# A change to a kernel

A Trainium2 kernel in raw Bass for eight cores. Each change is traced through the code before it is run; then its result is given, and at the end why.

## The inputs

From the reference program:

~~~python
D_MODEL = 2048
BATCH = 1
SEQ = 512
DEPTH = 1
D_A = D_MODEL // 2
D_B = D_MODEL // 2
A_HEADS = 8
A_EXPAND = D_A // A_HEADS
A_DV = D_A // A_HEADS
A_CHUNK = 64
B_HEADS = 16
B_KV_HEADS = 4
B_GROUP = B_HEADS // B_KV_HEADS
B_HEAD_DIM = D_B // B_HEADS
KV_DIM = B_KV_HEADS * B_HEAD_DIM
CMP_BLOCK = 32
CMP_STRIDE = 16
CMP_HIDDEN = 256
SLC_BLOCK = 64
SLC_TOP_N = 16
SLC_WEIGHTS = (1.0, 2.0, 2.0, 2.0, 1.0)
WINDOW = 512
Q_BLOCK = 128
ROPE_THETA = 500000.0
ROPE_DIM = B_HEAD_DIM // 4
D_FF = ((8 * D_MODEL // 3 + 255) // 256) * 256
EPS = 1e-6
NEG_INF = -1e30
FORCE_BONUS = 1e4
IN_SPLITS = (D_A, D_A, D_A, D_A, D_B, KV_DIM, KV_DIM, KV_DIM, KV_DIM, KV_DIM, KV_DIM, 3 * B_HEADS, D_MODEL, D_MODEL)
IN_COLS = 4 * D_A + D_B + 6 * KV_DIM + 3 * B_HEADS + 2 * D_MODEL
kernel_name = "hgrn2_nsa_parallel_hybrid_block"
_drawn_inputs = setup_inputs
def setup_inputs(seed: int = 0) -> dict:
    key = jax.random.key(seed)
    ks = jax.random.split(key, 32)
    L = DEPTH
    def nrm(k, shape, scale):
        return jax.random.normal(k, shape, jnp.float32) * scale
    def gain(k, shape):
        return 1.0 + 0.1 * jax.random.normal(k, shape, jnp.float32)
    flat = CMP_BLOCK * B_HEAD_DIM
    return {
        "x": nrm(ks[0], (BATCH, SEQ, D_MODEL), 1.0),
        "pre_mix_g": gain(ks[1], (L, D_MODEL)),
        "w_in": nrm(ks[2], (L, D_MODEL, IN_COLS), D_MODEL ** -0.5),
        "lb_table": nrm(ks[3], (L + 1, D_A), 0.5),
        "a_norm_g": gain(ks[4], (L, D_A)),
        "cmp_pe_k": nrm(ks[5], (L, CMP_BLOCK, B_HEAD_DIM), 0.1),
        "cmp_w1_k": nrm(ks[6], (L, flat, CMP_HIDDEN), flat ** -0.5),
        "cmp_b1_k": nrm(ks[7], (L, CMP_HIDDEN), 0.01),
        "cmp_w2_k": nrm(ks[8], (L, CMP_HIDDEN, B_HEAD_DIM), CMP_HIDDEN ** -0.5),
        "cmp_b2_k": nrm(ks[9], (L, B_HEAD_DIM), 0.01),
        "cmp_pe_v": nrm(ks[10], (L, CMP_BLOCK, B_HEAD_DIM), 0.1),
        "cmp_w1_v": nrm(ks[11], (L, flat, CMP_HIDDEN), flat ** -0.5),
        "cmp_b1_v": nrm(ks[12], (L, CMP_HIDDEN), 0.01),
        "cmp_w2_v": nrm(ks[13], (L, CMP_HIDDEN, B_HEAD_DIM), CMP_HIDDEN ** -0.5),
        "cmp_b2_v": nrm(ks[14], (L, B_HEAD_DIM), 0.01),
        "w_proj_a": nrm(ks[15], (L, D_A, D_MODEL), D_A ** -0.5),
        "w_proj_b": nrm(ks[16], (L, D_B, D_MODEL), D_B ** -0.5),
        "w_out": nrm(ks[17], (L, D_MODEL, D_MODEL), D_MODEL ** -0.5),
        "post_mix_g": gain(ks[18], (L, D_MODEL)),
        "pre_ffn_g": gain(ks[19], (L, D_MODEL)),
        "w_gate": nrm(ks[20], (L, D_MODEL, D_FF), D_MODEL ** -0.5),
        "w_up": nrm(ks[21], (L, D_MODEL, D_FF), D_MODEL ** -0.5),
        "w_down": nrm(ks[22], (L, D_FF, D_MODEL), D_FF ** -0.5),
        "post_ffn_g": gain(ks[23], (L, D_MODEL)),
    }
def setup_inputs(seed=0):
    import zlib
    import numpy as np
    out = dict(_drawn_inputs(seed))
    spreads = {}
    factors = {'cmp_pe_k': 8.0, 'cmp_b1_k': 64.0, 'cmp_b2_k': 200.0, 'cmp_b1_v': 8.0, 'cmp_b2_v': 8.0}
    for name, (base, spread) in spreads.items():
        noise = np.random.default_rng([zlib.crc32(name.encode()), seed]).standard_normal(out[name].shape)
        drawn = base * np.exp(spread * noise) if base else spread * noise
        out[name] = __import__('jax').numpy.asarray(drawn.astype(out[name].dtype))
    for name, factor in factors.items():
        out[name] = (out[name] * factor).astype(out[name].dtype)
    return out
~~~

## The kernel

This version passes the check below. Parts that the changes do not touch are left out, as marked.

~~~python
from contextlib import ExitStack
import numpy as np
import concourse.bass as bass
from concourse import mybir
F32 = mybir.dt.float32
F32R = mybir.dt.float32r
BF16 = mybir.dt.bfloat16
U32 = mybir.dt.uint32
ALU = mybir.AluOpType
ACT = mybir.ActivationFunctionType
AX = mybir.AxisListType
CORES = 8
P = 128
T = 512
OWN = T // CORES
PAST = T - OWN
D = 2048
DT = D // P
FF = 5632
FT = FF // P
FB = FF // 512
NT = T // P
HEADS = 8
KV = 4
DH = 64
PAIRS = 8
NC = 32
CB = 31
LEVELS = 7
EPS = 1e-6
NEG = -1e30
KB = 1024
UNIT = 1024
SPLIT_RING = 4
LEAD = SPLIT_RING - 1
RAW_BASE = 12 - SPLIT_RING
RAW_MORE = 23
Z_AT = 129.8125
DIRECT_EVERY = 8
ROUNDS = (
# ... lines 41 to 48 left out
ROUND_NAMES = [r[0] for r in ROUNDS]
FILLERS = ["pb0", "pb1", "pb2", "pb3"]
OWN_BANK = {b: 4 - (n + 1) % 2 for n, b in enumerate(FILLERS)}
OWN_BLOCKS = [b for r in ROUNDS for b in r[1] if b[:2] != "w1"] + FILLERS
LATE = ["pa0", "pa1", "pa2", "pa3"]
NEXT_X = ((2,), (3,), (4, 5), (6,), (7,))
FEATURE = ("C", "F0", "F1", "K")
def n_units(name):
    if name[:2] in ("w1", "pa", "pb"):
        return 4
    return FT // 2 if name[0] == "d" else 8
def weight_stream():
    stream, rest = [], []
# ... lines 62 to 75 left out
STREAM = weight_stream()
AT = {s: u for u, s in enumerate(STREAM)}
FIRST_LATE = AT["I1", 7] + 1
DIRECT = [u >= FIRST_LATE and (u - FIRST_LATE) % DIRECT_EVERY == 2 for u in range(len(STREAM))]
SPLIT_UNITS = [u for u in range(len(STREAM)) if not DIRECT[u]]
SPLIT_NO = {u: n for n, u in enumerate(SPLIT_UNITS)}
def turn_places():
    places = {}
    for n, b in enumerate(OWN_BLOCKS):
        end = AT[b, n_units(b) - 1]
        after = [s for s in STREAM[end + 1:] if s[0] in ROUND_NAMES]
        if b[:2] == "qb":
            places[after[1][0], after[1][1], 0] = b
        elif after:
            places[after[0][0], after[0][1], 1] = b
        else:
            places[(OWN_BLOCKS + LATE)[n + 1], 2, 0] = b
    return places
TURN_AT = turn_places()
TURN_LAG, VALUE_LAG = 2, 4
STEPS = 2 * PAIRS
LOGITS_FIRST = ("ma0", "ma1", "ma2", "ma3", "mb0", "mb1")
PARTS = ["wg", "cmp0", "cmp1", "k0", "q", "k1", "k2", "k3"]
SPLIT_AT = {("V", 4): "k0", ("V", 5): "q", ("V", 6): "k1", ("I0", 0): "k2", ("I0", 2): "k3"}
SPREAD_AT = [("o0", q, 0) for q in (4, 5, 6, 7)] + [("g3", q, 0) for q in (4, 5, 6, 7)]
LAST_SCORE, LAST_VALUE = ("I0", 7), ("I1", 1)
LAST_OWN_X = ("mb3", 7)
V_PRE, V_PREF, V_AN, V_L0, V_L1, V_B1K, V_B1V, V_N = 0, 16, 32, 40, 48, 56, 58, 60
K_ID, K_SUM, K_ROT, K_LEV, K_CM, K_C01, K_QC, K_QS, K_CC, K_SC, K_M01, K_N = (
    0, 128, 256, 384, 832, 864, 896, 904, 912, 944, 976, 980)
def step_of(name, q, s):
    if name in ("I0", "I1"):
        return 16 * int(name[1]) + 2 * q + s
    return None
def hybrid_block(nc, w, x_t, x_own, w_gate, vecs, consts, mask, rope_k, pe, w2, b2, g_post, g_postf, out):
    with ExitStack() as ctx:
        def sem(name):
            return ctx.enter_context(nc.semaphore(name))
        base = 16512
        def at(name, shape, dt, kb):
            return nc.alloc_sbuf_tensor_at(name, shape, dt, offset=base + int(kb * KB))
        slot_at = [4 * (SPLIT_RING + r) for r in range(RAW_BASE)] + [48 + 4 * r for r in range(18)] + [121, Z_AT + 44, Z_AT + 48, Z_AT + 68, Z_AT + 74]
        raw = [at(f"w_raw{r}", [P, UNIT], F32, kb) for r, kb in enumerate(slot_at)]
        low = [at(f"w_lo{r}", [P, UNIT], F32R, kb) for r, kb in enumerate(slot_at)]
        whi = [at(f"w_hi{r}", [P, UNIT], F32R, 4 * r) for r in range(SPLIT_RING)]
        XH = at("x_hi", [P, DT, T], F32R, 48)
        XL = at("x_lo", [P, DT, T], F32R, 80)
        XO = at("own_x_parts", [P, DT, P], F32R, 112)
        small_at = [120 * KB]
        def small(name, shape, dt=F32):
            size = int(np.prod(shape[1:])) * (2 if dt == BF16 else 4)
            t = nc.alloc_sbuf_tensor_at(name, shape, dt, offset=base + small_at[0])
            small_at[0] += -(-size // 32) * 32
            assert small_at[0] <= int(Z_AT * KB)
            return t
# ... lines 131 to 148 left out
        KC = small("k_cmp", [DH, KV, NC])
        VC = small("v_cmp", [NC, KV, DH])
# ... lines 151 to 162 left out
        sum_halves = con[:, K_SUM:K_SUM + OWN]
        def z(name, shape, dt, kb):
            return at(name, shape, dt, Z_AT + kb)
        XS = z("x_in", [P, DT, T], F32, 28)
        SS = z("square_sum_x", [P, T], F32, 62)
        SSO = z("square_sum_own", [P, P], F32, 64)
        RSTD = z("rstd_x", [P, T], F32, 60)
        RD = z("rstd_diagonal", [P, NT, P], F32, 66)
# ... lines 171 to 173 left out
        GL = z("gate_logits", [P, 2, 48], F32, 6)
        ob = [z(f"own_out{i}", [P, T], F32, 8 + 2 * i) for i in range(2)]
        SM = z("merge_gates", [P, 2, 4, 4, OWN], F32, 0)
        QA = z("q_a", [P, HEADS, OWN], F32, 62)
        SGA = z("silu_g", [P, HEADS, OWN], F32, 64)
        QT = z("queries", [P, 2 * PAIRS, OWN], F32, 68)
        RT = z("rope_tmp", [P, 4, 8, 8], F32, 76)
        pe2 = z("pe2", [P, 2, 16], F32, 76)
        w2s = z("w2s", [P, 2, 2, DH], F32, 76.5)
        KD = [z("cmp_in_k", [P, KV, T + 2], F32, 28), z("cmp_in_v", [P, KV, T + 2], F32, 36.25)]
        RF = [z("cmp_blocks_k", [P, 16, KV, CB], F32, 44.5), z("cmp_blocks_v", [P, 16, KV, CB], F32, 12)]
        RL = [z("cmp_lo_k", [P, 16, KV, CB], F32R, 44.5), z("cmp_lo_v", [P, 16, KV, CB], F32R, 12)]
        RH = [z("cmp_hi_k", [P, 16, KV, CB], F32R, 52.25), z("cmp_hi_v", [P, 16, KV, CB], F32R, 19.75)]
        CH = z("cmp_hidden_by_block", [KV * CB, 2 * P], F32, 70)
        HG = z("cmp_hidden", [P, 2, KV * CB], F32, 66)
        cmpo = [z("cmp_out_k", [DH, KV, NC], F32, 67), z("cmp_out_v", [DH, KV, NC], F32, 67.5)]
        FS = z("forget", [P, 4, T], F32, 0)
        FK = z("k_rest", [P, 2, T], F32, 28)
        FG = z("decay_rest", [P, PAST + 1], F32, 32)
        LP = z("prefix", [P, HEADS, OWN], F32, 34)
        KF = z("k_own", [P, HEADS, OWN], F32, 36)
        LX = z("suffix", [P, HEADS, OWN], F32, 38)
        QD = z("q_decayed", [P, 2, T // 2], F32, 40)
        KX = z("k_decayed", [P, 2, T], F32, 28)
        EQ = z("decay_q", [P, T // 2], F32, 32)
        EK = z("decay_k", [P, T // 2], F32, 33)
        EB = z("decay_all", [P, HEADS, OWN], F32, 42)
        KDT = z("k_rest_by_token", [P, HEADS, NT, P], F32, 12)
        ATT = z("att", [P, HEADS, OWN], F32, 72)
        IT = z("in_by_token", [P, 2, NT, T], F32, 28)
        ST = z("state", [P, HEADS, P], F32, 52)
        OSQ = z("o_sq", [P, T], F32, 60)
        OD = z("o_rstd_diagonal", [P, 4, P], F32, 18)
        OAF = z("oa", [P, HEADS, OWN], F32, 16)
        OAS = z("oa_parts", [P, HEADS, P], F32R, 52)
        kcs = z("rope_k", [P, 2, T], F32, 52)
        Kb = z("keys", [P, KV, T], F32, 44)
        QH = [z("q_hi_first", [P, PAIRS, OWN], F32R, 76), z("q_hi_second", [P, PAIRS, OWN], F32R, 6)]
        QL = z("q_lo", [P, 2 * PAIRS, OWN], F32R, 68)
        KH = z("keys_hi", [P, T], F32R, 4)
        KS = [z("keys_hi_over_lo", [P, KV, T], F32R, 28), z("keys_lo_over_hi", [P, KV, T], F32R, 44)]
        Vb = z("values", [P, NT, 2, KV, DH], F32, 52)
        PB = [z(f"probs{i}", [P, T], F32, 36 + 2 * i) for i in range(3)]
        PT = [z("probs_t0", [P, NT, P], F32, 42), z("probs_t1", [P, NT, P], F32, 60)]
        PC = z("probs_cmp", [P, PAIRS, NC], F32, 40)
        PCT = z("probs_cmp_t", [NC, PAIRS, P], F32, 72)
        OBF = z("ob", [P, PAIRS, OWN], F32, 66)
        OBS = z("ob_parts", [P, PAIRS, P], F32R, 56)
        YB = z("gated_b", [P, 4, 4, OWN], F32, 12)
        MF = z("merged", [P, 2, 4, OWN], F32, 16)
        MS = z("merged_parts", [P, DT, P], F32R, 20)
        XR = z("x_own", [OWN, D], F32, 28)
        GP = z("g_post", [OWN, D], F32, 36)
        H = z("h", [OWN, D], F32, 56)
        GPF = z("g_postf", [OWN, D], F32, 0)
        XF = z("h_parts", [P, DT, P], F32R, 64)
        HGF = z("h_gained", [P, 2, 4, OWN], F32, 28)
        HS = z("hidden_parts", [P, FT, P], F32R, 12)
        og = [ob[0], ob[1]]
        ou = [z(f"up_out{i}", [P, T], F32, 36 + 2 * i) for i in range(2)]
        SL = z("silu", [P, 2, 4 * OWN], F32, 40)
        HF = z("hidden", [P, 2, 4 * OWN], F32, 42)
        junk = z("junk", [OWN, T], F32, 54)
        Y = z("y", [OWN, D], F32, 36)
        ps = ctx.enter_context(nc.psum_tensor("ps", [P, 8, T], F32))
        x_in = [sem(f"x_in{i}") for i in range(8)]
        landed = [sem(f"unit_landed{r}") for r in range(RAW_BASE)] + x_in
# ... lines 241 to 243 left out
        hi_ready, lo_ready, unit_done, bank_done = sem("hi_ready"), sem("lo_ready"), sem("unit_done"), sem("bank_done")
# ... lines 245 to 274 left out
                             "hg_ready", "h_hi_ready", "h_lo_ready", "rh_half", "rh_ready"))
        gate_out, up_out, gate_turned, up_turned, silu_done, hid_ready, hid_hi, hid_lo = (sem(n) for n in (
            "gate_out", "up_out", "gate_turned", "up_turned", "silu_done", "hid_ready", "hid_hi_ready", "hid_lo_ready"))
        d_out, d_summed, d_sq, d_gained, y_ready, stored = (sem(n) for n in (
            "d_out", "d_summed", "d_sq", "d_gained", "y_ready", "stored"))
        block = ctx.enter_context(nc.Block())
        slot_of, before, use_of = [], [], []
        last, uses = {}, {}
        ring = list(range(RAW_BASE))
        freed = {AT["I1", q]: [RAW_BASE + q, RAW_BASE + 8 + q] for q in range(8)}
        for reader, slots in ((LAST_OWN_X, (16, 17)), (LAST_SCORE, (18, 19, 20, 21)), (LAST_VALUE, (22,))):
            freed[AT[reader]] = [RAW_BASE + r for r in slots] + freed.get(AT[reader], [])
        freed_by = {r: reader for reader, slots in freed.items() for r in slots}
        added = 0
        for u in range(len(STREAM)):
            slots = freed.pop(u - RAW_BASE - added, [])
            ring = slots + ring
            added += len(slots)
            if u == AT["g0", 0]:
                ring.remove(RAW_BASE + 21)
            r = ring.pop(0)
            ring.append(r)
            slot_of.append(r)
            before.append(last.get(r))
            uses[r] = uses.get(r, 1 if RAW_BASE <= r < RAW_BASE + 10 else 0) + 1
            use_of.append(uses[r])
            last[r] = u
        def wait_split(engine, u):
            engine.wait_ge(lo_ready, SPLIT_NO[u] + 1)
        def col(v, k):
            return vec[:, v + k:v + k + 1]
        def flat(t):
            return t.rearrange("p a b -> p (a b)")
        def halves(t, wid):
            v = flat(t[:]).rearrange("p (b h w) -> p b h w", h=2, w=wid)
            return v[:, :, 0, :], v[:, :, 1, :]
        def by_block(t, wid):
            return t.rearrange("p (b w) -> p b w", w=wid)
        def tiles8(t):
            return t.rearrange("p (a b) -> p a b", a=8)
        def tiles4(t):
            return t.rearrange("p (a b) -> p a b", a=4)
        @block.sync
        def _(sp):
            def load(u):
                r = slot_of[u]
                if before[u] is not None:
                    sp.wait_ge(unit_done, before[u] + 1)
                elif r >= RAW_BASE:
                    sp.wait_ge(unit_done, freed_by[r] + 1)
                sp.dma_start(raw[r][:], w[u]).then_inc(landed[r], 16)
            sp.dma_start(vec[:], vecs).then_inc(vec_in, 16)
            for u, (name, q) in enumerate(STREAM):
                if u < 8:
                    sp.dma_start(XS[:, 2 * u:2 * u + 2, :], x_t[2 * u:2 * u + 2].rearrange("k p t -> p k t")).then_inc(x_in[u], 16)
                load(u)
                if u == 8:
                    sp.dma_start(con[:], consts).then_inc(con_in, 16)
                    sp.dma_start(wgf[:], w_gate).then_inc(wg_in, 16)
                if (name, q) == ("C", 7):
                    sp.dma_start(mask_in[:], mask).then_inc(mask_in_s, 16)
            for c in range(4):
                sp.wait_ge(y_ready, c + 1)
                sp.dma_start(out[:, c * T:(c + 1) * T], Y[:, c * T:(c + 1) * T]).then_inc(stored, 16)
            sp.wait_ge(stored, 64)
        @block.gpsimd
        def _(pool):
            pool.dma_start(pe2[:], pe).then_inc(cmp_in, 16)
            pool.dma_start(w2s[:], w2).then_inc(cmp_in, 16)
            pool.dma_start(b2s[:], b2).then_inc(cmp_in, 16)
            def add_squares(g):
                if g <= 2:
                    pool.tensor_tensor(XS[:, 2 * g:2 * g + 2, :], XS[:, 2 * g:2 * g + 2, :], XS[:, 2 * g:2 * g + 2, :], ALU.mult)
                    pool.drain()
                else:
                    pool.wait_ge(sq_done, g - 2)
                if not g:
                    return
                o = pool.tensor_tensor(XS[:, 0:2, :], XS[:, 0:2, :], XS[:, 2 * g:2 * g + 2, :], ALU.add)
                if g == 3:
                    o.then_inc(half_summed, 1)
                else:
                    pool.drain()
            for g in range(8):
                k = slice(2 * g, 2 * g + 2)
                pool.wait_ge(x_lo, 2 * g + 2)
                pool.tensor_copy(XO[:, k, 0:OWN], XH[:, k, PAST:T])
                pool.tensor_copy(XO[:, k, OWN:P], XL[:, k, PAST:T]).then_inc(xo_ready, 1)
                if g <= 2:
                    add_squares(g)
                if g == 4:
                    add_squares(3)
            pool.wait_ge(kd_ready, 8)
            for x in range(2):
                pool.dma_start(KD[x][DH:P, 0::2, 0:T], KD[x][0:DH, 0::2, 1:T + 1]).then_inc(kd_in, 16)
                pool.dma_start(KD[x][0:DH, 1::2, 1:T + 1], KD[x][DH:P, 1::2, 0:T]).then_inc(kd_in, 16)
            pool.wait_ge(unit_done, AT["w1v", 3] + 1)
            pool.dma_start(kcs[:], rope_k).then_inc(kcs_in, 16)
            for kv in range(KV):
                lo, hi = Kb[:, kv, :].bitcast(F32R), KH
                pool.wait_ge(parts_lo, PARTS.index(f"k{kv}") + 1)
                pool.wait_ge(qe_ready, 1)
                pool.dma_start(KS[0][0:DH, kv, :], hi[0:DH]).then_inc(ks_ready, 16)
                pool.dma_start(KS[0][DH:P, kv, :], lo[0:DH]).then_inc(ks_ready, 16)
                pool.wait_ge(ks_ready, 64 * kv + 32)
                pool.dma_start(KS[1][0:DH, kv, :], lo[DH:P]).then_inc(ks_ready, 16)
                pool.wait_ge(ks_ready, 64 * kv + 48)
                pool.dma_start(KS[1][DH:P, kv, :], hi[DH:P]).then_inc(ks_ready, 16)
                pool.wait_ge(ks_ready, 64 * kv + 64)
            pool.wait_ge(ro_done, 1)
            pool.dma_start(XR[:], x_own).then_inc(gp_in, 16)
            pool.dma_start(GP[0:1], g_post).then_inc(gp_in, 16)
            pool.wait_ge(late_taken, 4)
            pool.dma_start(GPF[0:1], g_postf).then_inc(gpf_in, 16)
        @block.tensor
        def _(pe_):
            def mm(o, l, r, start, stop):
                return nc.tensor.matmul(o, l, r, start=start, stop=stop, skip_group_check=True)
            def keep_warm(bank, n):
                for _ in range(n):
                    mm(ps[:, bank, 0:P], ones[:], ones[:], True, True)
            turns = [0]
            def turn_slot():
                pe_.wait_ge(turn_taken, turns[0])
                turns[0] += 1
# ... lines 400 to 425 left out
            def turn_probs(k):
                turn_slot()
                pe_.wait_ge(p_ready, k + 1)
                for c in range(NT):
                    o = nc.tensor.transpose(ps[:, 5, c * P:(c + 1) * P], PB[k % 3][:, c * P:(c + 1) * P], ident)
                o.then_inc(turn_done, 1)
# ... lines 432 to 466 left out
            def states(half):
                pe_.wait_ge(it_ready, half + 1)
                for h in range(4 * half, 4 * half + 4):
                    for c in range(NT):
                        o = mm(ps[:, 6 + half, (h % 4) * P:(h % 4 + 1) * P], KDT[:, h, c, :],
                               IT[:, half, c, (h % 4) * P:(h % 4 + 1) * P], c == 0, c == NT - 1)
                o.then_inc(st_done, 1)
            def turn_kd(h):
                pe_.wait_ge(kd_done, h + 1)
                if h:
                    pe_.wait_ge(kdt_ready, h)
                else:
                    pe_.wait_ge(kc_ready, 1)
                for c in range(NT):
                    o = nc.tensor.transpose(ps[:, 6, c * P:(c + 1) * P], FK[:, h % 2, c * P:(c + 1) * P], ident)
                o.then_inc(kdt_done, 1)
            def turn_hidden(x):
                pe_.wait_ge(hidden_out, x + 1)
                for m in range(2):
                    o = nc.tensor.transpose(ps[:, 6 + x, (2 + m) * P:(2 + m) * P + KV * CB], CH[:, m * P:(m + 1) * P],
                                            ident[0:KV * CB, 0:KV * CB])
                o.then_inc(hidden_turned, 1)
            def compress_out(x):
                pe_.wait_ge(gelu_done, x + 1)
                pe_.wait_ge(cmp_in, 48)
                for m in range(2):
                    o = mm(ps[0:DH, 6 + x, 0:KV * CB], w2s[:, x, m, :], HG[:, m, :], m == 0, m == 1)
                o.then_inc(w2_done, 1)
# ... lines 495 to 633 left out
            def turn_late(n):
                pe_.wait_ge(late_out, n + 1)
                if n == 1:
                    pe_.wait_ge(own_taken, len(OWN_BLOCKS))
                if n >= 2:
                    pe_.wait_ge(late_taken, n - 1)
                for c in range(4):
                    o = mm(ps[:, 2 + n % 2, c * OWN:(c + 1) * OWN], ob[n % 2][:, c * P:(c + 1) * P], sum_halves, True, True)
                o.then_inc(late_turned, 1)
            def spread_gain(n):
                if n < 4:
                    pe_.wait_ge(late_out, 4)
                    pe_.wait_ge(gp_in, 32)
                else:
                    pe_.wait_ge(h_lo, 4)
                    pe_.wait_ge(gpf_in, 16)
                if n % 4 >= 2:
                    pe_.wait_ge(gain_ready, n - 1)
                row, cols = (GP, GPF)[n // 4], slice(n % 4 * T, (n % 4 + 1) * T)
                mm(ps[0:OWN, n // 4 * 2 + n % 2, :], ones[0:1, 0:OWN], row[0:1, cols], True, True).then_inc(gain_spread, 1)
            def sum_out(j):
                pe_.wait_ge(o_out, j + 1)
                if j == 0:
                    pe_.wait_ge(oa_ready, 1)
                if j >= 2:
                    pe_.wait_ge(o_sq, j - 1)
                    pe_.wait_ge(o_gained, j - 1)
                mm(ps[0:OWN, 6 + j % 2, :], sum_halves, ob[j % 2][:], True, True).then_inc(o_summed, 1)
            def turn_gate(j):
                pe_.wait_ge(gate_out, j + 1)
                if j < 2:
                    pe_.wait_ge(o_sq, 4)
                    pe_.wait_ge(o_gained, 4)
                else:
                    pe_.wait_ge(hid_ready, j - 1)
                for c in range(4):
                    o = mm(ps[:, 6 + j % 2, c * OWN:(c + 1) * OWN], og[j % 2][:, c * P:(c + 1) * P], sum_halves, True, True)
                o.then_inc(gate_turned, 1)
            def turn_up(j):
                pe_.wait_ge(up_out, j + 1)
                pe_.wait_ge(silu_done, j + 1)
                for c in range(4):
                    o = mm(ps[:, 6 + j % 2, (4 + c) * OWN:(5 + c) * OWN], ou[j % 2][:, c * P:(c + 1) * P], sum_halves, True, True)
                o.then_inc(up_turned, 1)
            def sum_down(j):
                pe_.wait_ge(d_out, j + 1)
                if j >= 2:
                    pe_.wait_ge(d_sq, j - 1)
                    pe_.wait_ge(d_gained, j - 1)
                mm(ps[0:OWN, 2 + j % 2, :], sum_halves, ob[j % 2][:], True, True).then_inc(d_summed, 1)
            def all_tokens(u, name, q):
                hi_w, lo_w = whi[SPLIT_NO[u] % SPLIT_RING], low[slot_of[u]]
                rnd = ROUND_NAMES.index(name)
                if (name, q) == ("C", 0):
                    for part, (w, x) in enumerate(((hi_w, XH), (hi_w, XL), (lo_w, XH))):
                        if part == 0:
                            pe_.wait_ge(hi_ready, 1)
                            pe_.wait_ge(x_hi, 2)
                        elif part == 1:
# ... lines 693 to 695 left out
                        for k in range(2):
                            for c in range(4):
                                done = mm(ps[:, c, :], w[:, k * T + c * P:k * T + (c + 1) * P], x[:, k, :], part + k == 0, False)
                    done.then_inc(unit_done, 1)
                    return
                for j in range(2):
# ... lines 702 to 707 left out
                    for c in range(4):
# ... lines 709 to 721 left out
                        if k == DT - 1 and c < 3:
                            done.then_inc(bank_done, 1)
                done.then_inc(unit_done, 1)
            def own_tokens(u, name, q, parts, bank, last_q):
                side(name, q, 0)
                if DIRECT[u]:
                    pe_.wait_ge(landed[slot_of[u]], 16 * use_of[u])
                else:
                    wait_split(pe_, u)
                for j in range(2):
                    ws = slice(j * T, (j + 1) * T)
                    k = 2 * q + j
                    end = q == last_q and j == 1
                    if DIRECT[u]:
                        done = mm(ps[:, bank, :], parts[:, k, :].bitcast(F32), raw[slot_of[u]][:, ws], k == 0, end)
                    else:
                        hi_w, lo_w = whi[SPLIT_NO[u] % SPLIT_RING], low[slot_of[u]]
                        mm(ps[:, bank, :], parts[:, k, :], hi_w[:, ws], k == 0, False)
                        done = mm(ps[:, bank, :], parts[:, k, :], lo_w[:, ws], False, end)
                done.then_inc(unit_done, 1)
            def hidden_cmp(u, x, q):
                hi_w, lo_w = whi[SPLIT_NO[u] % SPLIT_RING], low[slot_of[u]]
# ... lines 744 to 749 left out
                for jl in range(4):
# ... lines 751 to 755 left out
                    done = mm(o, lo, hi_w[:, ws], False, j == 15)
                done.then_inc(unit_done, 1)
            pe_.wait_ge(const_ok, 1)
            keep_warm(7, 16)
            for u, (name, q) in enumerate(STREAM):
# ... lines 761 to 785 left out
                elif name[0] == "o":
                    j = int(name[1])
                    if j == 0 and q == 0:
                        pe_.wait_ge(turn_taken, turns[0])
                        pe_.wait_ge(own_taken, len(OWN_BLOCKS))
                    if j >= 2 and q == 0:
                        pe_.wait_ge(o_out, j - 1)
# ... lines 793 to 832 left out
        def _(act):
            act_fn = nc.scalar.activation
            def load_root():
                act_fn(root_warm[:], zero[:], ACT.Sqrt)
            def split_hi(n):
                if n >= len(SPLIT_UNITS):
                    return
                u = SPLIT_UNITS[n]
                r = slot_of[u]
                if n >= SPLIT_RING:
                    act.wait_ge(unit_done, SPLIT_UNITS[n - SPLIT_RING] + 1)
                act.wait_ge(landed[r], 16 * use_of[u])
                act_fn(whi[n % SPLIT_RING][:], raw[r][:], ACT.Copy).then_inc(hi_ready, 1)
            def round_x(g):
                act.wait_ge(x_in[g], 16)
                for k in (2 * g, 2 * g + 1):
                    act_fn(XH[:, k, :], XS[:, k, :], ACT.Identity, scale=col(V_PRE, k)).then_inc(x_hi, 1)
            def square_x(g):
                act.wait_ge(x_lo, 2 * g + 2)
                v = XS[:, 2 * g:2 * g + 2, :]
                act_fn(v, v, ACT.Square).then_inc(sq_done, 1)
            turns = [0]
            def turned():
                turns[0] += 1
                act.wait_ge(turn_done, turns[0])
            def take_own(name):
                n = OWN_BLOCKS.index(name)
                act.wait_ge(unit_done, AT[name, n_units(name) - 1] + 1)
                act.wait_ge(rstd_ready, 1)
                if n >= 2:
                    act.wait_ge(turn_done, turn_no[OWN_BLOCKS[n - 2]])
                scale = {"qb": rq[:], "pb": 1.0}.get(name[:2], rt[:, NT:NT + 1])
                act_fn(ob[n % 2][:], ps[:, OWN_BANK.get(name, 4), :], ACT.Identity, scale=scale).then_inc(own_taken, 1)
            turn_no = {}
            def take_turn(name):
# ... lines 868 to 871 left out
                if name[:2] == "qa":
                    act_fn(flat(QA[:, 4 * j:4 * j + 4, :]), quarter, ACT.Copy).then_inc(turn_taken, 1)
                elif name[:2] == "pb":
                    act_fn(flat(YB[:, j]), quarter, ACT.Copy).then_inc(turn_taken, 1)
                elif name[:2] == "sg":
                    act_fn(flat(SGA[:, 4 * j:4 * j + 4, :]), quarter, ACT.Silu).then_inc(turn_taken, 1)
                elif name[:2] == "qb":
                    v = QT[:, 8 * j:8 * j + 8, :]
                    act_fn(flat(v[0:DH]), ps[0:DH, 5, :], ACT.Copy)
                    act_fn(flat(v[DH:P]), ps[0:DH, 5, :], ACT.Copy).then_inc(turn_taken, 1)
                else:
                    if name == "mb0":
                        act.wait_ge(ks_ready, 64 * KV)
                    act_fn(flat(SM[:, 0 if name[1] == "a" else 1, j]), quarter,
                           ACT.Copy if name in LOGITS_FIRST else ACT.Sigmoid).then_inc(turn_taken, 1)
            def decays(lev):
                wid = 1 << (lev - 1)
                act.wait_ge(px_ready, lev)
                act_fn(by_block(EQ[:], wid), halves(LP, wid)[1], ACT.Exp)
                act_fn(by_block(EK[:], wid), halves(LX, wid)[0], ACT.Exp).then_inc(dec_done, 1)
            def exponentiate(k):
                act.wait_ge(max_ready, k + 1)
                if k >= 2:
                    act.wait_ge(turn_done, prob_turn[k - 3])
                act_fn(PB[k % 3][:], ps[:, 6, :], ACT.Exp, bias=negmax[:, k % 4:k % 4 + 1],
                       accum_out=expsum[:, k % 4:k % 4 + 1]).then_inc(exp_done, 1)
            prob_turn = {}
            def round_queries():
                act.drain()
                for half in range(2):
                    o = act_fn(QH[half][:], QT[:, 8 * half:8 * half + 8, :], ACT.Copy)
                o.then_inc(parts_hi, 1)
            def round_keys(kv):
                act.wait_ge(k_ready, kv + 1)
                if kv:
                    act.wait_ge(ks_ready, 64 * kv)
                act_fn(KH[:], Kb[:, kv, :], ACT.Copy).then_inc(parts_hi, 1)
            def take_probs(k):
                turned()
                prob_turn[k] = turns[0]
                if k >= 2:
                    act.wait_ge(v_done, k - 1)
                act_fn(flat(PT[k % 2][:]), ps[:, 5, :], ACT.Copy).then_inc(turn_taken, 1)
            def take_hidden(x):
                act.wait_ge(unit_done, AT[("w1k", "w1v")[x], 3] + 1)
                if x:
                    act.wait_ge(hidden_turned, 1)
                act_fn(CH[:], ps[0:KV * CB, 6 + x, 0:2 * P], ACT.Copy).then_inc(hidden_out, 1)
            def gelu(x):
                act.wait_ge(hidden_turned, x + 1)
                if x:
                    act.wait_ge(w2_done, 1)
                for m in range(2):
                    o = act_fn(HG[:, m, :], ps[:, 6 + x, (2 + m) * P:(2 + m) * P + KV * CB], ACT.Gelu_apprx_tanh,
                               bias=col((V_B1K, V_B1V)[x], m))
                o.then_inc(gelu_done, 1)
            def bias_cmp(x):
                act.wait_ge(w2_done, x + 1)
                act.wait_ge(cmp_in, 48)
                act_fn(cmpo[x][:, :, 0:CB], ps[0:DH, 6 + x, 0:KV * CB].rearrange("p (a b) -> p a b", a=KV),
                       ACT.Identity, bias=b2s[:, x:x + 1]).then_inc(cmp_biased, 1)
            def norm_square(src, n, j, done, summed):
                act.wait_ge(summed, j + 1)
                act_fn(junk[:], src, ACT.Square, accum_out=ssq[:, n, j:j + 1]).then_inc(done, 1)
                act.drain()
            def norm_root(n):
                act.wait_ge(tot_ready, n + 1)
                act_fn(tot[:, n:n + 1], tot[:, n:n + 1], ACT.Sqrt, bias=eps[0:OWN, 0:1], scale=1.0 / D).then_inc(nstd_ready, 1)
            def hi_part(dst, src, ready, n, done):
                act.wait_ge(ready, n)
                act_fn(dst, src, ACT.Copy).then_inc(done, 1)
            def side(name, q):
                here = (name, q)
# ... lines 945 to 947 left out
                if here == ("C", 5):
                    act.wait_ge(wg_in, 16)
                    act_fn(wgs[:, :, 0], wgf[:], ACT.Copy).then_inc(parts_hi, 1)
                if here == ("F0", 1):
                    act.wait_ge(lb_shifted, 1)
# ... lines 953 to 961 left out
                if here == ("C", 7):
                    act.wait_ge(rrow_done, 1)
                    act_fn(RSTD[:], ps[:, 6, :], ACT.Copy).then_inc(rrow_ready, 1)
                    act.wait_ge(glog_done, 1)
                    act.wait_ge(rstd_ready, 1)
# ... lines 967 to 1038 left out
                if here in (("pb0", 0), ("pb0", 2)):
                    half = q // 2
                    act.wait_ge(st_done, half + 1)
                    act_fn(flat(ST[:, 4 * half:4 * half + 4, :]), ps[:, 6 + half, :], ACT.Copy).then_inc(st_ready, 1)
                if here == ("pb1", 1):
                    act.wait_ge(ro_done, 1)
# ... lines 1045 to 1050 left out
                if name in LATE and q == 3:
                    n = LATE.index(name)
                    act.wait_ge(unit_done, AT[name, 3] + 1)
                    act.wait_ge(turn_done, turn_no[OWN_BLOCKS[n - 2 if n < 2 else -1]])
                    if n >= 2:
                        act.wait_ge(late_turned, n - 1)
                    act_fn(ob[n % 2][:], ps[:, n % 2, :], ACT.Copy).then_inc(late_out, 1)
                if q == 3 and (name in LATE[1:] or name == "o0"):
                    j = LATE.index(name) - 1 if name != "o0" else 3
                    act.wait_ge(m_ready, j + 1)
                    act_fn(MS[:, 4 * j:4 * j + 4, 0:OWN], MF[:, j % 2], ACT.Copy).then_inc(m_hi, 1)
                if (name, q, 0) in SPREAD_AT:
                    n = SPREAD_AT.index((name, q, 0))
                    row, cols = (GP, GPF)[n // 4], slice(n % 4 * T, (n % 4 + 1) * T)
                    act.wait_ge(gain_spread, n + 1)
                    act_fn(row[:, cols], ps[0:OWN, n // 4 * 2 + n % 2, :], ACT.Copy).then_inc(gain_ready, 1)
                if name[0] == "o" and q == 2 and name != "o0":
                    j = int(name[1]) - 1
                    norm_square(ps[0:OWN, 6 + j % 2, :], 0, j, o_sq, o_summed)
                if name[0] == "o" and q == 7:
                    j = int(name[1])
                    act.wait_ge(unit_done, AT[name, 7] + 1)
                    if j < 2:
                        act.wait_ge(late_turned, 3 + j)
                    else:
                        act.wait_ge(o_summed, j - 1)
                    act_fn(ob[j % 2][:], ps[:, 4 + j % 2, :], ACT.Copy).then_inc(o_out, 1)
                if here == ("g0", 0):
                    norm_square(ps[0:OWN, 7, :], 0, 3, o_sq, o_summed)
# ... lines 1080 to 1086 left out
                if here == ("g0", 6):
                    norm_root(1)
                    act.wait_ge(rh_half, 5)
                    act_fn(rh[DH:P, :], rn[0:OWN, 1:2], ACT.Copy)
                    act_fn(rh[0:DH, :], rn[0:OWN, 1:2], ACT.Copy).then_inc(rh_ready, 1)
                if name[0] == "g" and q == 7:
                    j = int(name[1:])
                    act.wait_ge(unit_done, AT[name, 7] + 1)
                    if j < 2:
                        act.wait_ge(o_summed, 3 + j)
# ... lines 1097 to 1106 left out
                if here == ("d0", 3) or (name[0] == "g" and name != "g0" and q == 3):
                    j = int(name[1:]) - 1 if name[0] == "g" else FB - 1
                    act.wait_ge(hid_ready, j + 1)
                    act_fn(HS[:, 4 * j:4 * j + 4, 0:OWN], tiles4(HF[:, j % 2, :]), ACT.Copy).then_inc(hid_hi, 1)
                if name[0] == "d" and q == 2 and name != "d0":
                    j = int(name[1]) - 1
                    norm_square(ps[0:OWN, 2 + j % 2, :], 2, j, d_sq, d_summed)
                if name[0] == "d" and q == FT // 2 - 1:
                    j = int(name[1])
                    act.wait_ge(unit_done, AT[name, q] + 1)
                    if j < 2:
                        act.wait_ge(gate_turned, FB - 1 + (1 - j))
                        act.wait_ge(gate_turned, FB)
                    else:
                        act.wait_ge(d_summed, j - 1)
                    act_fn(ob[j % 2][:], ps[:, j % 2, :], ACT.Copy).then_inc(d_out, 1)
            act.wait_ge(const_ok, 1)
            load_root()
# ... lines 1125 to 1138 left out
        def _(dve):
            tt, ts, stt = nc.vector.tensor_tensor, nc.vector.tensor_scalar, nc.vector.scalar_tensor_tensor
            MUL, ADD, SUB, MAX = ALU.mult, ALU.add, ALU.subtract, ALU.max
            def then():
                dve.drain()
            def split_lo(n):
                if n >= len(SPLIT_UNITS):
                    return
                r, p = slot_of[SPLIT_UNITS[n]], n % SPLIT_RING
                dve.wait_ge(hi_ready, n + 1)
                tt(low[r][:], raw[r][:], whi[p][:].bitcast(F32), SUB).then_inc(lo_ready, 1)
            def rest_x(g):
                for k in (2 * g, 2 * g + 1):
                    dve.wait_ge(x_hi, k + 1)
                    stt(XL[:, k, :], XS[:, k, :], col(V_PRE, k), XH[:, k, :].bitcast(F32), MUL, SUB).then_inc(x_lo, 1)
            def lo_part(dst, src, hi, ready, n, done):
                dve.wait_ge(ready, n)
                tt(dst, src, hi.bitcast(F32), SUB).then_inc(done, 1)
            def wait_bank(name, c):
                if c < 3:
                    dve.wait_ge(bank_done, 3 * ROUND_NAMES.index(name) + c + 1)
                else:
                    dve.wait_ge(unit_done, AT[name, 7] + 1)
            def take_cmp():
                dve.wait_ge(rrow_ready, 1)
                for c in range(4):
                    wait_bank("C", c)
                    x, pair = c // 2, c % 2
                    tt(KD[x][0:DH, 2 * pair, 1:T + 1], ps[0:DH, c, :], RSTD[0:DH], MUL).then_inc(kd_ready, 1)
                    tt(KD[x][DH:P, 2 * pair + 1, 0:T], ps[DH:P, c, :], RSTD[DH:P], MUL).then_inc(kd_ready, 1)
                    dve.wait_ge(kd_ready, 2 * c + 2)
                    dve.sem_inc(pre_taken, 1)
            def blocks(x):
                dve.wait_ge(kd_in, 64)
                dve.wait_ge(cmp_in, 48)
                for kv in range(KV):
                    for jh in range(2):
                        src = KD[x][:, kv, 1 + 16 * jh:1 + 16 * jh + 16 * CB].rearrange("p (n s) -> p s n", s=16)[:, 0:16:2, :]
                        o = tt(RF[x][:, 8 * jh:8 * jh + 8, kv, :], src,
                               pe2[:, x, 8 * jh:8 * jh + 8].unsqueeze(2).to_broadcast([P, 8, CB]), ADD)
                o.then_inc(blocks_ready, 1)
            def take_forget(half):
                for i in range(4):
                    wait_bank(f"F{half}", i)
                    tt(FS[:, i, :], ps[:, i, :], RSTD[:], MUL).then_inc(f_taken, 1)
                    dve.wait_ge(f_taken, 4 * half + i + 1)
                    dve.sem_inc(pre_taken, 1)
# ... lines 1186 to 1241 left out
            def maxima(k):
                dve.wait_ge(s_done, k + 1)
                nc.vector.tensor_reduce(negmax[:, k % 4:k % 4 + 1], ps[:, 6, :], AX.X, MAX, negate=True).then_inc(max_ready, 1)
            def weigh(k):
                hp, b = k // 2, k % 2
                r = slice(k % 4, k % 4 + 1)
                dve.wait_ge(exp_done, k + 1)
                dve.reciprocal(rsum[:, r], expsum[:, r])
                then()
                tt(rsum[:, r], rsum[:, r], gates[:, hp, 1 + b:2 + b], MUL)
                then()
                ts(PB[k % 3][:], PB[k % 3][:], rsum[:, r], None, MUL).then_inc(p_ready, 1)
            def take_in(half):
                if half:
                    dve.wait_ge(v_done, STEPS)
                for c in range(NT):
                    wait_bank(f"I{half}", c)
                    o = ts(IT[:, half, c, :], ps[:, c, :], rtm[:, c:c + 1], None, MUL)
                    o.then_inc(pre_taken, 1)
                dve.wait_ge(pre_taken, 24 + 4 * half)
                dve.sem_inc(it_ready, 1)
            def side(name, q):
# ... lines 1264 to 1486 left out
                if name[0] == "u" and q == 7:
                    j = int(name[1:])
                    dve.wait_ge(unit_done, AT[name, 7] + 1)
                    dve.wait_ge(rh_ready, 1)
                    if j >= 2:
                        dve.wait_ge(up_turned, j - 1)
                    ts(ou[j % 2][:], ps[:, 4 * (j % 2) + 1, :], rh[:], None, MUL).then_inc(up_out, 1)
                if q == 2 and (here == ("d0", 2) or (name[0] == "g" and name != "g0")):
                    j = int(name[1:]) - 1 if name[0] == "g" else FB - 1
# ... lines 1496 to 1506 left out
            def gain_out(j):
                dve.wait_ge(o_sq, j + 1)
                dve.wait_ge(gain_ready, j + 1)
                tt(H[:, j * T:(j + 1) * T], ps[0:OWN, 6 + j % 2, :], GP[:, j * T:(j + 1) * T], MUL).then_inc(o_gained, 1)
            def gain_down(j):
                dve.wait_ge(d_sq, j + 1)
                dve.wait_ge(gain_ready, 4 + j + 1)
                tt(Y[:, j * T:(j + 1) * T], ps[0:OWN, 2 + j % 2, :], GPF[:, j * T:(j + 1) * T], MUL).then_inc(d_gained, 1)
# ... lines 1515 to 1537 left out
def by_tile(v):
    return v.reshape(-1, P).T
def rope_tables(pos):
    half = 8
    inv = np.float32(500000.0) ** (-np.arange(half, dtype=np.float32) * np.float32(2.0) / np.float32(16))
    ang = np.asarray(pos).astype(np.float32)[:, None] * inv[None, :]
    return np.cos(ang), np.sin(ang)
def rope_rows(pos):
    cos, sin = rope_tables(pos)
    c, s = np.ones((DH, len(pos)), np.float32), np.zeros((DH, len(pos)), np.float32)
    for r in (0, 8):
        c[r:r + 8], s[r:r + 8] = cos.T, sin.T
    return c, s
def core_constants(core):
# ... lines 1552 to 1566 left out
    t = np.tile(own, 2)[:, None]
# ... lines 1568 to 1571 left out
    cos, sin = rope_tables(np.tile(own, 2))
# ... lines 1573 to 1577 left out
    rope = np.stack([np.tile(rc, (2, 1)), np.tile(rs, (2, 1))], axis=1)
    return k, mask, np.ascontiguousarray(rope)
def kernel(**inputs):
# ... lines 1581 to 1593 left out
    stream = np.empty((len(STREAM), P, UNIT), np.float32)
    for u, (name, q) in enumerate(STREAM):
        if name in ("w1k", "w1v"):
            piece = a["cmp_w1_" + name[2]][0].reshape(4, 4, P, 2 * P)[q]
            stream[u] = piece.transpose(1, 0, 2).reshape(P, UNIT)
        else:
            stream[u] = wide[name][2 * P * q:2 * P * (q + 1)].reshape(2, P, 512).transpose(1, 0, 2).reshape(P, UNIT)
    x = a["x"][0]
    shared = {
        "w_gate": np.ascontiguousarray(w_in[:, 6656:6704].reshape(DT, P, 48).transpose(1, 0, 2)),
        "vecs": np.ascontiguousarray(np.concatenate([by_tile(v) for v in (
            a["pre_mix_g"][0], a["pre_ffn_g"][0], a["a_norm_g"][0], a["lb_table"][0], a["lb_table"][1],
            a["cmp_b1_k"][0], a["cmp_b1_v"][0])], axis=1)),
        "pe": np.ascontiguousarray(np.stack([a["cmp_pe_" + v][0].reshape(16, P).T for v in "kv"], axis=1)),
# ... lines 1608 to 1626 left out
    args = [nc.dram_tensor("in_" + n, v.shape, mybir.dt.from_np(v.dtype), kind="ExternalInput").ap()
            for n, v in arrays.items()]
    res = nc.dram_tensor("out", [OWN, D], F32, kind="ExternalOutput").ap()
# ... lines 1630 to 1633 left out
~~~

## The check

Each version is built for the chip and then run in the instruction-level simulator with its race detector on. The run must end, and the outputs must be finite and agree with the reference within bounds. A version can fail by a data race, a semaphore race, a deadlock, NaN or inf, wrong values, a read of memory that it has not written, or a refusal by the build. The simulator fills memory that was never written with NaN and refuses most reads of bytes that still belong to an earlier tile.

## Change 1, to the kernel above

~~~diff
--- before.py
+++ after.py
@@ -103,6 +103,40 @@
 V_PRE, V_PREF, V_AN, V_L0, V_L1, V_B1K, V_B1V, V_N = 0, 16, 32, 40, 48, 56, 58, 60
 K_ID, K_SUM, K_ROT, K_LEV, K_CM, K_C01, K_QC, K_QS, K_CC, K_SC, K_M01, K_N = (
     0, 128, 256, 384, 832, 864, 896, 904, 912, 944, 976, 980)
+SLOT_AT = ([4 * (SPLIT_RING + r) for r in range(RAW_BASE)] + [48 + 4 * r for r in range(18)]
+           + [121, Z_AT + 44, Z_AT + 48, Z_AT + 68, Z_AT + 74])
+def plan_slots():
+    slot_of, before, use_of, lands = [], [], [], []
+    last, uses = {}, {}
+    ring = list(range(RAW_BASE))
+    freed = {AT["I1", q]: [RAW_BASE + q - 1, RAW_BASE + q, RAW_BASE + 8 + q - 1, RAW_BASE + 8 + q] for q in (1, 3, 5, 7)}
+    for reader, slots in ((LAST_OWN_X, (16, 17)), (LAST_SCORE, (18, 19, 20, 21)), (LAST_VALUE, (22,))):
+        freed[AT[reader]] = [RAW_BASE + r for r in slots] + freed.get(AT[reader], [])
+    freed_by = {r: reader for reader, slots in freed.items() for r in slots}
+    added = 0
+    for u in range(len(STREAM)):
+        slots = freed.pop(u - RAW_BASE - added, [])
+        ring = slots + ring
+        added += len(slots)
+        if u == AT["g0", 0]:
+            ring.remove(RAW_BASE + 21)
+        r = ring.pop(0)
+        ring.append(r)
+        slot_of.append(r)
+        before.append(last.get(r))
+        first = u - 1
+        if first >= FIRST_LATE and lands[first] == slot_of[first] and r == slot_of[first] + 1 and SLOT_AT[r] == SLOT_AT[r - 1] + 4:
+            lands.append(lands[u - 1])
+            use_of.append(use_of[u - 1])
+        else:
+            uses[r] = uses.get(r, 1 if RAW_BASE <= r < RAW_BASE + 10 else 0) + 1
+            lands.append(r)
+            use_of.append(uses[r])
+        last[r] = u
+    return slot_of, before, use_of, lands, freed_by
+SLOT_OF, BEFORE, USE_OF, LANDS, FREED_BY = plan_slots()
+def is_pair(u):
+    return u + 1 < len(STREAM) and LANDS[u] == SLOT_OF[u] and LANDS[u + 1] == SLOT_OF[u] != SLOT_OF[u + 1]
 def step_of(name, q, s):
     if name in ("I0", "I1"):
         return 16 * int(name[1]) + 2 * q + s
@@ -114,9 +148,17 @@
         base = 16512
         def at(name, shape, dt, kb):
             return nc.alloc_sbuf_tensor_at(name, shape, dt, offset=base + int(kb * KB))
-        slot_at = [4 * (SPLIT_RING + r) for r in range(RAW_BASE)] + [48 + 4 * r for r in range(18)] + [121, Z_AT + 44, Z_AT + 48, Z_AT + 68, Z_AT + 74]
-        raw = [at(f"w_raw{r}", [P, UNIT], F32, kb) for r, kb in enumerate(slot_at)]
-        low = [at(f"w_lo{r}", [P, UNIT], F32R, kb) for r, kb in enumerate(slot_at)]
+        slot_of, before, use_of, lands, freed_by = SLOT_OF, BEFORE, USE_OF, LANDS, FREED_BY
+        raw, low, raw_pair = [], [], {}
+        for n, (kb, count) in enumerate(((4 * SPLIT_RING, RAW_BASE), (48, 18), (121, 1), (Z_AT + 44, 2), (Z_AT + 68, 1), (Z_AT + 74, 1))):
+            whole = at(f"w_raw{n}", [P, count * UNIT], F32, kb)
+            rest = at(f"w_lo{n}", [P, count * UNIT], F32R, kb)
+            for i in range(count):
+                assert SLOT_AT[len(raw)] == kb + 4 * i
+                if i + 1 < count:
+                    raw_pair[len(raw)] = whole[:, i * UNIT:(i + 2) * UNIT]
+                raw.append(whole[:, i * UNIT:(i + 1) * UNIT])
+                low.append(rest[:, i * UNIT:(i + 1) * UNIT])
         whi = [at(f"w_hi{r}", [P, UNIT], F32R, 4 * r) for r in range(SPLIT_RING)]
         XH = at("x_hi", [P, DT, T], F32R, 48)
         XL = at("x_lo", [P, DT, T], F32R, 80)
@@ -278,27 +320,6 @@
         d_out, d_summed, d_sq, d_gained, y_ready, stored = (sem(n) for n in (
             "d_out", "d_summed", "d_sq", "d_gained", "y_ready", "stored"))
         block = ctx.enter_context(nc.Block())
-        slot_of, before, use_of = [], [], []
-        last, uses = {}, {}
-        ring = list(range(RAW_BASE))
-        freed = {AT["I1", q]: [RAW_BASE + q, RAW_BASE + 8 + q] for q in range(8)}
-        for reader, slots in ((LAST_OWN_X, (16, 17)), (LAST_SCORE, (18, 19, 20, 21)), (LAST_VALUE, (22,))):
-            freed[AT[reader]] = [RAW_BASE + r for r in slots] + freed.get(AT[reader], [])
-        freed_by = {r: reader for reader, slots in freed.items() for r in slots}
-        added = 0
-        for u in range(len(STREAM)):
-            slots = freed.pop(u - RAW_BASE - added, [])
-            ring = slots + ring
-            added += len(slots)
-            if u == AT["g0", 0]:
-                ring.remove(RAW_BASE + 21)
-            r = ring.pop(0)
-            ring.append(r)
-            slot_of.append(r)
-            before.append(last.get(r))
-            uses[r] = uses.get(r, 1 if RAW_BASE <= r < RAW_BASE + 10 else 0) + 1
-            use_of.append(uses[r])
-            last[r] = u
         def wait_split(engine, u):
             engine.wait_ge(lo_ready, SPLIT_NO[u] + 1)
         def col(v, k):
@@ -316,13 +337,22 @@
             return t.rearrange("p (a b) -> p a b", a=4)
         @block.sync
         def _(sp):
+            def wait_free(u):
+                if before[u] is not None:
+                    sp.wait_ge(unit_done, before[u] + 1)
+                elif slot_of[u] >= RAW_BASE:
+                    sp.wait_ge(unit_done, freed_by[slot_of[u]] + 1)
             def load(u):
                 r = slot_of[u]
-                if before[u] is not None:
-                    sp.wait_ge(unit_done, before[u] + 1)
-                elif r >= RAW_BASE:
-                    sp.wait_ge(unit_done, freed_by[r] + 1)
-                sp.dma_start(raw[r][:], w[u]).then_inc(landed[r], 16)
+                if u and lands[u] != r:
+                    return
+                wait_free(u)
+                if is_pair(u):
+                    wait_free(u + 1)
+                    both = w[u:u + 2].rearrange("u p f -> (u p f)").rearrange("(p f) -> p f", p=P)
+                    sp.dma_start(raw_pair[r], both).then_inc(landed[r], 16)
+                else:
+                    sp.dma_start(raw[r], w[u]).then_inc(landed[r], 16)
             sp.dma_start(vec[:], vecs).then_inc(vec_in, 16)
             for u, (name, q) in enumerate(STREAM):
                 if u < 8:
@@ -725,7 +755,7 @@
             def own_tokens(u, name, q, parts, bank, last_q):
                 side(name, q, 0)
                 if DIRECT[u]:
-                    pe_.wait_ge(landed[slot_of[u]], 16 * use_of[u])
+                    pe_.wait_ge(landed[lands[u]], 16 * use_of[u])
                 else:
                     wait_split(pe_, u)
                 for j in range(2):
@@ -838,11 +868,11 @@
                 if n >= len(SPLIT_UNITS):
                     return
                 u = SPLIT_UNITS[n]
-                r = slot_of[u]
+                r, land = slot_of[u], lands[u]
                 if n >= SPLIT_RING:
                     act.wait_ge(unit_done, SPLIT_UNITS[n - SPLIT_RING] + 1)
-                act.wait_ge(landed[r], 16 * use_of[u])
-                act_fn(whi[n % SPLIT_RING][:], raw[r][:], ACT.Copy).then_inc(hi_ready, 1)
+                act.wait_ge(landed[land], 16 * use_of[u])
+                act_fn(whi[n % SPLIT_RING][:], raw[r], ACT.Copy).then_inc(hi_ready, 1)
             def round_x(g):
                 act.wait_ge(x_in[g], 16)
                 for k in (2 * g, 2 * g + 1):
@@ -1146,7 +1176,7 @@
                     return
                 r, p = slot_of[SPLIT_UNITS[n]], n % SPLIT_RING
                 dve.wait_ge(hi_ready, n + 1)
-                tt(low[r][:], raw[r][:], whi[p][:].bitcast(F32), SUB).then_inc(lo_ready, 1)
+                tt(low[r], raw[r], whi[p][:].bitcast(F32), SUB).then_inc(lo_ready, 1)
             def rest_x(g):
                 for k in (2 * g, 2 * g + 1):
                     dve.wait_ge(x_hi, k + 1)
@@ -1598,6 +1628,10 @@
             stream[u] = piece.transpose(1, 0, 2).reshape(P, UNIT)
         else:
             stream[u] = wide[name][2 * P * q:2 * P * (q + 1)].reshape(2, P, 512).transpose(1, 0, 2).reshape(P, UNIT)
+    for u in range(len(STREAM)):
+        if is_pair(u):
+            both = np.concatenate([stream[u], stream[u + 1]], axis=1)
+            stream[u:u + 2] = both.reshape(2, P, UNIT)
     x = a["x"][0]
     shared = {
         "w_gate": np.ascontiguousarray(w_in[:, 6656:6704].reshape(DT, P, 48).transpose(1, 0, 2)),
~~~

### Trace

1. The diff, in order.
 - Module level: `SLOT_AT`, `plan_slots()`, `is_pair`. Slots of the X region are freed four at a time at I1 units 1, 3, 5, 7. A new list `lands` names the semaphore slot of each unit.
 - `raw`, `low`, `raw_pair`: one tensor per contiguous group, cut into 4 KiB views (8 KiB for `raw_pair`).
 - The slot plan inside the kernel is removed, now held at module level.
 - SP `load`: `wait_free`, one DMA of [128, 2048] for a pair, the second unit skipped.
 - PE direct wait and ACT `split_hi` wait: `landed[lands[u]]`. ACT and DVE lose `[:]` on `raw` and `low`.
 - Host: the two units of a pair are interleaved by partition.

2. Addresses. Groups are (16, 8), (48, 18), (121, 1), (Z+44, 2), (Z+68, 1), (Z+74, 1) KiB: 31 slots, as before. `4 * SPLIT_RING` is 16 and slot 0 was at 4·4 = 16. Slot 7 is at 44, slot 8 at 48, slot 25 at 116, slot 26 at 121. Z_AT is 129.8125, exact in binary, so the `==` asserts hold. No byte moves, hence no space sum. Slices of a tensor are access patterns, and `raw[...][:, ws]` slices them again, as in `low[slot_of[u]]` use. The names `w_raw0..5` and `w_lo0..5` are distinct.

3. Can the plan pair slots that have no `raw_pair` entry? The test is `SLOT_AT[r] == SLOT_AT[r - 1] + 4`, and slot 7 at 44 and slot 8 at 48 satisfy it across two groups. `raw_pair[7]` does not exist, so slot 8 directly after slot 7 would raise a KeyError. Slot 8 is RAW_BASE + 0, freed at I1 unit 1. That key also belongs to LAST_VALUE = ("I1", 1), whose slot 22 is put in front: the list is [30, 8, 9, 16, 17]. These five go to the head of the ring at one trip and are popped in order, so 8 follows 30. The next key is six higher, while five slots lower `u - RAW_BASE - added` by five; it is met six trips later, after all five are appended behind each other. The ring is cyclic, and only slot 29 is ever removed. Thus 30 always stands before 8, and the missing entry is never asked for.

4. The other adjacencies: 0..7 have entries 0..6, 8..25 have entries 8..24, 27-28 has 27. Slots 26, 29 and 30 are not 4 KiB after their neighbours (121 against 116; Z+68 against Z+48; Z+74 against Z+68). Each pair accepted lies inside one group.

5. Are all keys of `freed` still met? The value v = u − 8 − added rises by one per trip and falls back on an insertion. From v at a four-slot insertion the next value is v − 3, and v + 6 comes ten trips after. Four new slots and six old ones are used in between. Nothing is skipped, and [10, 11, 18, 19], [12, 13, 20, 21], [14, 15, 22, 23] follow whole.

6. Are freed bytes still safe? Slot 8 + q holds XH tiles 2q and 2q+1; slot 16 + q the XL ones. Unit I1 q is their last reader by the old plan. Slots 8, 9, 16, 17 now wait for I1 unit 1, which is not earlier than I1 units 0 and 1. Slots 24, 25, 26..29 and 30 keep their readers. The matmuls of TensorE complete in program order, by the Trainium skill's TensorE page, so `unit_done` ≥ reader + 1 covers them.

7. SP waits. Old sequence: wait for u, DMA, wait for u+1, DMA. New: both waits, then one DMA. For the second, `before[u+1]` or `freed_by` is still waited for, so neither the raw copy nor the low part written over it in place is overwritten early. Deadlock? The second's wait names a unit about a whole ring earlier, at least 8 units before u+1, whose slot differs from u's; PE reaches it without u. No cycle forms through this wait.

8. Semaphore counts. For a first unit or a single, `uses[r]` rises by one and one DMA adds 16 to `landed[r]`. For a second, neither rises, and it copies the leader's `use_of`. Example: slot 8 on its first use starts from 1 (its `x_in[0]` took 16 for x), so its use is 2 and the wait is 32; in its first pair its use is 3, and slot 9 waits for the same 48 on `landed[8]`. Slot 9's own `x_in[1]` stays at 32 in that pair, and if slot 9 ever leads again, its count is then 3. Consistent. Units before FIRST_LATE + 1 cannot be seconds, so the start is untouched. Which semaphores stand at slots 16 and up is in lines left out; the initial count of 1 for 16 and 17 is kept.

9. Could two DMAs share a semaphore in flight? The next load that leads from r waits for `unit_done` of the unit previously in r. That unit's consumer waited for the full 16 of the pair DMA, so that DMA has landed whole, even if r+1 is not yet read. When the pairing repeats, the wait for r+1 is added as well. If parity shifts, leaders change (say 3-4 to 2-3), and `landed[3]` gets no new increment then. A late waiter on the second unit would find its threshold already met by the earlier DMA alone. This is the case the Trainium skill's DMA page warns of (two in flight filling one count), and it does not arise.

10. Removal at g0. Slot 29 (Z+68) lies under `h_parts` Z+64..72, built after o3 is summed. Any unit in slot 29 precedes g0, so PE has read it by o3's last `unit_done`. The rotated order of slots changes nothing there. Removing 29 joins 28 to an old slot: never 29, and not slot 8.

11. Data. The host concatenates to [128, 2048] and stores it flat over two units. The device flattens `w[u:u+2]` and splits with p = 128: row p is 2048 consecutive words, first half unit u, second half unit u+1. `raw_pair[r]` is [128, 2048] over slots r and r+1, so slot r receives u. A triple is excluded by `lands[first] == slot_of[first]`, so the host rewrites disjoint pairs, by the same `is_pair`. Row runs are 8 KiB, 128 partitions, far from descriptor limits.

12. Readers. Split units: ACT waits on `landed[land]`, DVE follows through `hi_ready`. Direct units: PE waits on `landed[lands[u]]`. A pair may hold one direct and one split unit; each waits on the same count. Hidden parts of `all_tokens` and `hidden_cmp` use `whi` and `low`, and their units come before the late pairs.

13. Weighing. No fault was found. The riskiest access is the DMA into slot r+1 under the leader's semaphore, closed by `wait_free(u + 1)` and `use_of.append(use_of[u - 1])`; the riskiest build point is slot 7 to 8, closed by slot 30 heading that list. The forecast is a pass.

Verdict before the run: it passes the check (chance of passing: 88 in 100).

### Result

The version passed the check. It also gave the right result on a Trainium2 chip.

## Why change 1 passed

A near version read memory that it had not written, or went out of bounds:

~~~text
RuntimeError: Attempt to read data for sbuf tensor w_raw27_76 (id: 33) accessed memory that's potentially conflicting with
  - w_raw_pair27_105 (line 150, 
~~~

From that version to this one:

~~~diff
--- before.py
+++ after.py
@@ -150,7 +150,14 @@
             return nc.alloc_sbuf_tensor_at(name, shape, dt, offset=base + int(kb * KB))
         slot_of, before, use_of, lands, freed_by = SLOT_OF, BEFORE, USE_OF, LANDS, FREED_BY
-        raw = [at(f"w_raw{r}", [P, UNIT], F32, kb) for r, kb in enumerate(SLOT_AT)]
-        raw_pair = {r: at(f"w_raw_pair{r}", [P, 2 * UNIT], F32, kb) for r, kb in enumerate(SLOT_AT[:-1]) if SLOT_AT[r + 1] == kb + 4}
-        low = [at(f"w_lo{r}", [P, UNIT], F32R, kb) for r, kb in enumerate(SLOT_AT)]
+        raw, low, raw_pair = [], [], {}
+        for n, (kb, count) in enumerate(((4 * SPLIT_RING, RAW_BASE), (48, 18), (121, 1), (Z_AT + 44, 2), (Z_AT + 68, 1), (Z_AT + 74, 1))):
+            whole = at(f"w_raw{n}", [P, count * UNIT], F32, kb)
+            rest = at(f"w_lo{n}", [P, count * UNIT], F32R, kb)
+            for i in range(count):
+                assert SLOT_AT[len(raw)] == kb + 4 * i
+                if i + 1 < count:
+                    raw_pair[len(raw)] = whole[:, i * UNIT:(i + 2) * UNIT]
+                raw.append(whole[:, i * UNIT:(i + 1) * UNIT])
+                low.append(rest[:, i * UNIT:(i + 1) * UNIT])
         whi = [at(f"w_hi{r}", [P, UNIT], F32R, 4 * r) for r in range(SPLIT_RING)]
         XH = at("x_hi", [P, DT, T], F32R, 48)
@@ -344,7 +351,7 @@
                     wait_free(u + 1)
                     both = w[u:u + 2].rearrange("u p f -> (u p f)").rearrange("(p f) -> p f", p=P)
-                    sp.dma_start(raw_pair[r][:], both).then_inc(landed[r], 16)
+                    sp.dma_start(raw_pair[r], both).then_inc(landed[r], 16)
                 else:
-                    sp.dma_start(raw[r][:], w[u]).then_inc(landed[r], 16)
+                    sp.dma_start(raw[r], w[u]).then_inc(landed[r], 16)
             sp.dma_start(vec[:], vecs).then_inc(vec_in, 16)
             for u, (name, q) in enumerate(STREAM):
@@ -866,5 +873,5 @@
                     act.wait_ge(unit_done, SPLIT_UNITS[n - SPLIT_RING] + 1)
                 act.wait_ge(landed[land], 16 * use_of[u])
-                act_fn(whi[n % SPLIT_RING][:], raw[r][:], ACT.Copy).then_inc(hi_ready, 1)
+                act_fn(whi[n % SPLIT_RING][:], raw[r], ACT.Copy).then_inc(hi_ready, 1)
             def round_x(g):
                 act.wait_ge(x_in[g], 16)
@@ -1170,5 +1177,5 @@
                 r, p = slot_of[SPLIT_UNITS[n]], n % SPLIT_RING
                 dve.wait_ge(hi_ready, n + 1)
-                tt(low[r][:], raw[r][:], whi[p][:].bitcast(F32), SUB).then_inc(lo_ready, 1)
+                tt(low[r], raw[r], whi[p][:].bitcast(F32), SUB).then_inc(lo_ready, 1)
             def rest_x(g):
                 for k in (2 * g, 2 * g + 1):
~~~

The place most likely to break is the memory under a pair. One DMA now fills two 4 KiB slots, while ACT, DVE and PE read each slot alone. In this version `raw_pair[len(raw)] = whole[:, i * UNIT:(i + 2) * UNIT]` and `raw.append(whole[:, i * UNIT:(i + 1) * UNIT])` are views of one tensor, so the bytes the DMA writes and the bytes later read carry the same name.

The near version allocated `w_raw_pair27` as a tensor of its own over the bytes of `w_raw27` and the slot after it. Its DMA wrote under the pair's name and the reader asked for `w_raw27`. The message names exactly these two: a read of `w_raw27_76` meets bytes that still belong to `w_raw_pair27_105`. The rule comes from the message and the stated check, which refuses a read of bytes that belong to an earlier tile. The same addresses and data moved in both versions, so likely only the checker objected; the near version's chip run is not shown.

Ordering holds as well: `wait_free(u + 1)` keeps the second slot's earlier readers ahead of the wide DMA, and `lands.append(lands[u - 1])` with `use_of.append(use_of[u - 1])` makes both readers wait for the one increment of 16.

The trace in hindsight. The forecast was right. Steps 7, 8 and 11 close waits, counts and layout. Step 2 came nearest to the deciding point but treated the views only as addresses and syntax; that writer and reader share one tensor's name was not said, so the real risk was only partly closed.

Step 3's "it is met six trips later" is false. After a five-slot insertion the next value is v − 4, so the next key, v + 6, comes at the eleventh trip; ten trips is the distance between the four-slot insertions of step 5. Its conclusion stands, since the insertion trip already pops the first new slot and all five are used before the next insertion. That the keys of I1 are six apart, on which steps 3 and 5 rest, depends on the left-out lines of `ROUNDS` and `weight_stream()`.

Step 10's account of when `h_parts` is built rests on left-out lines. The pass settles that no missing pair entry is asked for in the build.

To carry over. When one transfer is widened to fill two buffers that are read separately, check that the wide destination and the narrow sources are views of one tensor, and that both old readers are waited for before it and both new readers wait for its one increment.
